# A change to a kernel

A Trainium2 kernel in Tile. Each change is traced through the code before it is run; then its result is given, and at the end why.

## The inputs

From the reference program:

~~~python
D_MODEL = 2048
BATCH = 1
SEQ = 256
DEPTH = 2
GRID_W = 64
CTX_LEN = 256
GLA_HEADS = 4
GLA_DK = 256
GLA_DV = 256
GLA_KEY_W = GLA_HEADS * GLA_DK
GLA_VAL_W = GLA_HEADS * GLA_DV
GLA_GATE_RANK = 16
GLA_TAU = 16.0
GLA_CHUNK = 64
CONV_W = D_MODEL // 2
CONV_K = 3
POOL_W = D_MODEL
POOL_WINDOWS = (2, 4, 8, 16)
POOL_GROUP = POOL_W // len(POOL_WINDOWS)
E_SIZES = (GLA_KEY_W, GLA_VAL_W, GLA_GATE_RANK, GLA_GATE_RANK, GLA_KEY_W, GLA_VAL_W,
           CONV_W, CONV_W, CONV_W, CONV_W)
E_IN = sum(E_SIZES)
E_STATE_COLS = GLA_KEY_W + GLA_VAL_W + 2 * GLA_GATE_RANK
E_MIX = GLA_VAL_W + CONV_W
O_IN = 2 * POOL_W
LN_EPS = 1e-5
kernel_name = 'hybrid_gla_shortconv_pool_deepnorm_prefix'
_drawn_inputs = setup_inputs
def setup_inputs(seed: int = 0) -> dict:
    key = jax.random.key(seed)
    ks = jax.random.split(key, 20)
    ne = (DEPTH + 1) // 2
    no = DEPTH // 2
    beta = (8.0 * DEPTH) ** -0.25
    def nrm(k, shape, s):
        return jax.random.normal(k, shape, jnp.float32) * s
    return {
        'x': nrm(ks[0], (BATCH, SEQ, D_MODEL), 1.0),
        'c': nrm(ks[1], (BATCH, D_MODEL), 1.0),
        'ctx': nrm(ks[2], (BATCH, CTX_LEN, D_MODEL), 1.0),
        'c_ctx': nrm(ks[3], (D_MODEL,), 1.0),
        'w_ada': nrm(ks[4], (DEPTH, D_MODEL, 3 * D_MODEL), 0.5 * D_MODEL ** -0.5),
        'b_ada': nrm(ks[5], (DEPTH, 3 * D_MODEL), 0.02),
        'ln_g': 1.0 + nrm(ks[6], (DEPTH, D_MODEL), 0.02),
        'ln_b': nrm(ks[7], (DEPTH, D_MODEL), 0.02),
        'w_in_e': nrm(ks[8], (ne, D_MODEL, E_IN), D_MODEL ** -0.5),
        'w_gate_f': nrm(ks[9], (ne, GLA_GATE_RANK, GLA_KEY_W), GLA_GATE_RANK ** -0.5),
        'b_gate_f': nrm(ks[10], (ne, GLA_KEY_W), 0.1),
        'w_gate_b': nrm(ks[11], (ne, GLA_GATE_RANK, GLA_KEY_W), GLA_GATE_RANK ** -0.5),
        'b_gate_b': nrm(ks[12], (ne, GLA_KEY_W), 0.1),
        'gla_norm_w': 1.0 + nrm(ks[13], (ne, GLA_DV), 0.02),
        'conv_w': nrm(ks[14], (ne, CONV_K, CONV_W), CONV_K ** -0.5),
        'w_out_e': nrm(ks[15], (ne, E_MIX, D_MODEL), beta * E_MIX ** -0.5),
        'w_in_o': nrm(ks[16], (no, D_MODEL, O_IN), D_MODEL ** -0.5),
        'w_pool': nrm(ks[17], (no, len(POOL_WINDOWS), POOL_GROUP, POOL_GROUP), POOL_GROUP ** -0.5),
        'pool_scale': 1.0 + nrm(ks[18], (no, POOL_W), 0.02),
        'w_out_o': nrm(ks[19], (no, POOL_W, D_MODEL), beta * POOL_W ** -0.5),
    }
def setup_inputs(seed=0):
    import zlib
    import numpy as np
    out = dict(_drawn_inputs(seed))
    spreads = {}
    factors = {'ctx': 6.51,
     'c_ctx': 8.0,
     'b_ada': 6.833,
     'w_gate_f': 8.0,
     'b_gate_f': 8.0,
     'w_gate_b': 8.0,
     'b_gate_b': 8.0,
     'gla_norm_w': 48.163,
     'pool_scale': 49.293}
    for name, (base, spread) in spreads.items():
        noise = np.random.default_rng([zlib.crc32(name.encode()), seed]).standard_normal(out[name].shape)
        drawn = base * np.exp(spread * noise) if base else spread * noise
        out[name] = jnp.asarray(drawn.astype(out[name].dtype))
    for name, factor in factors.items():
        out[name] = (out[name] * factor).astype(out[name].dtype)
    return out
~~~

## The kernel

This version passes the check below. Parts that the changes do not touch are left out, as marked.

~~~python
# ... lines 1 to 5 stand in the diff
from concourse.masks import make_identity
from concourse._compat import with_exitstack
F32 = mybir.dt.float32
F32R = mybir.dt.float32r
I32 = mybir.dt.int32
AF = mybir.ActivationFunctionType
ALU = mybir.AluOpType
AX = mybir.AxisListType
PSUM = bass.MemoryType.PSUM
P = 128
# ... lines 16 to 28 stand in the diff
    tc: tile.TileContext,
    x: bass.AP,
    c: bass.AP,
    ctx_in: bass.AP,
    c_ctx: bass.AP,
# ... lines 34 to 50 left out
):
    nc = tc.nc
    names = {}
    def nm(s):
        names[s] = names.get(s, 0) + 1
        return f"{s}_{names[s]}"
    cpool = ctx.enter_context(tc.tile_pool(name="cpool", bufs=1))
    wraw = ctx.enter_context(tc.tile_pool(name="wraw", bufs=4))
    whp = ctx.enter_context(tc.tile_pool(name="whp", bufs=4))
    wlp = ctx.enter_context(tc.tile_pool(name="wlp", bufs=4))
# ... lines 61 to 66 stand in the diff
        return s4p.tile(shape, dt, tag="s4", name=nm(name))
    def mp(shape, name="mp"):
        return mpp.tile(shape, F32, tag="mp", name=nm(name))
    def acc_bank(name="acc"):
        return accp.tile([P, 512], F32, tag="acc", name=nm(name))
# ... lines 72 to 74 left out
    def small(shape, name):
        return smp.tile(shape, F32, tag=name, name=nm(name))
    x0, cx0, o0 = x[0], ctx_in[0], out[0]
    ident = const([P, P], F32, "ident")
    make_identity(nc, ident)
    def load_unit(src, k0, nk, n0, nw=512):
        r = raw_tile([P, nk, nw])
        nc.sync.dma_start(
# ... lines 83 to 139 stand in the diff
        nk = 2048 // nw
        for k0 in range(0, KT, nk):
            r = load_unit(w_ada[layer], k0, nk, n0, nw)
            for j in range(nk):
                kt = k0 + j
                g = kt % 4
                nc.tensor.matmul(
                    out=ps[32 * g : 32 * g + 32, :], lhsT=sil[:, kt, :], rhs=r[:, j, :],
# ... lines 148 to 157 stand in the diff
        red = small([P, 4, 2], "red")
        nc.vector.tensor_reduce(
            out=red[:, :n, :], in_=pt.rearrange("p q (g v) -> p q v g", g=4)[:, :, 0:2, :], axis=AX.X, op=ALU.add
        )
        b = bias.unsqueeze(2).to_broadcast([P, n, 2])
# ... lines 163 to 169 left out
    for q in range(4):
        uxh.append(slot([P, 4, SEQ], F32R, "uxh"))
        uxl.append(slot([P, 4, SEQ], F32R, "uxl"))
        uch.append(slot([P, 4, SEQ], F32R, "uch"))
        ucl.append(slot([P, 4, SEQ], F32R, "ucl"))
    def utile(m, kt):
        hs, ls = (uxh, uxl) if m < 2 else (uch, ucl)
# ... lines 177 to 202 stand in the diff
                nc.tensor.transpose(out=px[:, 256 + t * P : 256 + (t + 1) * P], in_=cs[:, t, j * P : (j + 1) * P], identity=ident)
            ux, uc = u[:, kt % 2, 0:256], u[:, kt % 2, 256:512]
            nc.scalar.activation(ux, px[:, 0:256], AF.Identity, bias=shT[:, kt, 0:1], scale=scT[:, kt, 0:1])
            nc.vector.tensor_scalar(
                out=uc, in0=px[:, 256:512], scalar1=scT[:, kt, 1:2], scalar2=shT[:, kt, 1:2], op0=ALU.mult, op1=ALU.add
# ... lines 208 to 213 left out
            if i == 3:
                pr = mp([P, 512], "pr")
                for g in range(4):
                    kk = kt - 3 + g
                    nc.tensor.matmul(
                        out=pr[32 * g : 32 * g + 32, :], lhsT=wr[:, kk, :], rhs=quad_u[kk // 2][:, kk % 2, :],
                        start=True, stop=True,
                    )
                if q == 0:
# ... lines 223 to 241 stand in the diff
            try:
                budget -= next(bg[0])
            except StopIteration:
                bg.pop(0)
# ... lines 246 to 264 stand in the diff
            try:
                next(ada_bg[0])
                n -= 1
            except StopIteration:
                ada_bg.pop(0)
    def ada_acc_gen(layer, n0, hold):
        ps = mp([P, 512], "adl")
        for k0 in range(0, KT, 4):
            r = load_unit(w_ada[layer], k0, 4, n0)
            for j in range(4):
                nc.tensor.matmul(
                    out=ps[32 * j : 32 * j + 32, :], lhsT=sil[:, k0 + j, :], rhs=r[:, j, :],
                    start=k0 == 0, stop=k0 == KT - 4)
            if k0 < KT - 4:
# ... lines 279 to 297 stand in the diff
                if not hold:
                    yield
            ada_to_cols(hold[0], 512, dst[:, 4 * nb : 4 * nb + 4, :], bias[:, 4 * nb : 4 * nb + 4], one)
            yield
    LEVELS = (1, 2, 4, 8, 16, 32)
# ... lines 303 to 323 left out
    ones = const([P, P], F32, "ones")
# ... lines 325 to 330 left out
    def to_channels(nat, dst, use_act):
        n = len(dst) * 4
        for ct in range(0, n, 2):
            pt = mp([P, 2, SEQ], "nT")
# ... lines 335 to 345 left out
    def kt_gen():
        yield from to_channels(knat[0:2], kTx, True)
        yield from to_channels(knat[2:4], kTc, False)
    gates = {}
    def gate_gen():
# ... lines 351 to 395 stand in the diff
                    go = g[:, 2 * half : 2 * half + 2, :]
                    eo = e[:, 2 * half : 2 * half + 2, :]
                    for i in range(2):
                        gi, xi, ei, ci = go[:, i, :], xin[:, i, :], eo[:, i, :], cin[:, i, :]
                        if d == 0:
# ... lines 401 to 404 left out
                        else:
                            nc.vector.tensor_tensor_scan(
                                out=gi[:, ::-1], data0=rst64, data1=xi[:, ::-1], initial=0.0, op0=ALU.mult, op1=ALU.add)
                            nc.vector.tensor_tensor_scan(
                                out=ei, data0=ones[:, 0:1].to_broadcast([P, 256]), data1=ci, initial=0.0, op0=ALU.mult, op1=ALU.add)
                    nc.vector.tensor_tensor(out=eo, in0=eo, in1=cin, op=ALU.subtract)
                    yield 1800
                nc.scalar.activation(e, e, AF.Exp, scale=-1.0 / TAU)
                nc.vector.tensor_tensor(out=e, in0=e, in1=kTc[hp], op=ALU.mult)
# ... lines 414 to 453 stand in the diff
    ybl = [None, None]
    gs = {}
    def gla_gen(hp):
        gf, kcf = gates[hp]["f"]
        gb, kcb = gates[hp]["b"]
# ... lines 459 to 468 left out
        def scores(xk, xq):
            ps = mp([P, 4, P], "ps")
# ... lines 471 to 477 left out
        ps = scores(kt_, qt)
        nc.vector.tensor_tensor(out=S, in0=ps, in1=two_i.unsqueeze(1).to_broadcast([P, 4, P]), op=ALU.mult)
        yield 700
        for m in LEVELS:
# ... lines 482 to 500 left out
            ps = scores(xk, xq)
# ... lines 502 to 519 left out
        ps = mp([P, 4, P], "p64")
# ... lines 521 to 532 left out
        def scale(t, s, n, w=1):
            sl = t[:, :, 64 * n : 64 * (n + w)]
# ... lines 535 to 539 left out
        ps = mp([P, 4, P], "pcr")
# ... lines 541 to 557 left out
        for h in range(2):
            ps = mp([P, 2, SEQ], "pcx")
# ... lines 560 to 571 left out
        for t in range(2):
# ... lines 573 to 583 left out
            rstd = rsqrt(ssq, 1.0 / 256.0)
            for h in range(2):
                nc.vector.scalar_tensor_tensor(
                    out=y[:, t, h * 256 : (h + 1) * 256], in0=po[:, h, :], scalar=rstd[:, h : h + 1],
                    in1=gs[hp][:, t, h * 256 : (h + 1) * 256], op0=ALU.mult, op1=ALU.mult)
            pt = mp([P, 4, P], "yT")
            for q in range(4):
                nc.tensor.transpose(out=pt[:, q, :], in_=y[:, t, q * P : (q + 1) * P], identity=ident)
# ... lines 592 to 605 stand in the diff
        gs[nb] = slot([P, 2, 512], F32, "gs")
        def f(m, a):
            nc.scalar.activation(gs[nb][:, m, :], a, AF.Silu)
            v = gs[nb][:, m, :].rearrange("p (h n) -> p h n", h=2)
            nc.vector.tensor_tensor(out=v, in0=v, in1=gw.unsqueeze(1).to_broadcast([P, 2, 256]), op=ALU.mult)
# ... lines 611 to 617 stand in the diff
    for i in range(2):
        n0 = i * 512
        u = slot([P, 2, 512], F32, "ca")
        g = slot([P, 2, 512], F32, "cg")
# ... lines 622 to 630 left out
        for c2 in range(0, 4, 2):
# ... lines 632 to 638 left out
            for j in range(2):
                ct = i * 4 + c2 + j
# ... lines 641 to 644 left out
                nc.vector.scalar_tensor_tensor(out=d4[:, :, 1:64], in0=u4[:, :, 0:63], scalar=cwT[0][:, ct : ct + 1], in1=d4[:, :, 1:64], op0=ALU.mult, op1=ALU.add)
                nc.vector.scalar_tensor_tensor(out=d4[:, :, 0:63], in0=u4[:, :, 1:64], scalar=cwT[2][:, ct : ct + 1], in1=d4[:, :, 0:63], op0=ALU.mult, op1=ALU.add)
            dd = cv[:, c2 : c2 + 2, :]
            nc.vector.tensor_tensor(out=dd, in0=pp, in1=dd, op=ALU.mult)
# ... lines 649 to 684 stand in the diff
        i = (kt % 8) // 4
        s = slice(m * P, (m + 1) * P)
        return h[i][:, kt % 4, s], l[i][:, kt % 4, s]
    def res0(nb):
        r = slot([P, 2, 512], F32, "xr")
        nc.gpsimd.dma_start(r, x0[:, nb * 512 : (nb + 1) * 512].rearrange("(t p) n -> p t n", p=P))
# ... lines 691 to 725 stand in the diff
        return t
    def x1_gen():
        for nb in range(4):
            for row, op in ((ln_g[0], ALU.mult), (ln_b[0], ALU.add)):
# ... lines 730 to 750 stand in the diff
        for c2 in range(0, 4, 2):
            pt = mp([P, 2, SEQ], "zT")
            for j in range(2):
                for m in range(2):
# ... lines 755 to 757 left out
        tt = nc.vector.tensor_tensor
# ... lines 759 to 785 left out
        tt(out=zl, in0=z, in1=zh.bitcast(F32), op=ALU.subtract)
# ... lines 787 to 792 left out
        accs = [acc_bank("pacc") for _ in range(2)]
# ... lines 794 to 796 left out
        gemm(w_pool[0, g], 0, (0,), range(2), getz, accs, budget=B)
# ... lines 798 to 803 left out
        for c2 in range(0, 4, 2):
            pt = mp([P, 2, SEQ], "y1T")
# ... lines 806 to 808 left out
            s2 = slice(c2, c2 + 2)
            nc.scalar.copy(yh[:, s2, :], pt)
            tt(out=yl[:, s2, :], in0=pt, in1=yh[:, s2, :].bitcast(F32), op=ALU.subtract)
    def getu_o(m, kt):
        s = slice(m * P, (m + 1) * P)
        return y1h[kt // 4][:, kt % 4, s], y1l[kt // 4][:, kt % 4, s]
# ... lines 815 to 831 stand in the diff
def kernel(**inputs):
    import numpy as _np
    import concourse.bacc as _bacc
    import concourse.tile as _tile
# ... lines 836 to 839 left out
    for name in _INS:
        a = _np.ascontiguousarray(inputs[name])
        arrays[f"in_{name}_dram"] = a
        args.append(nc.dram_tensor(f"in_{name}_dram", a.shape, _mybir.dt.from_np(a.dtype), kind="ExternalInput").ap())
    for i, (shape, dtype) in enumerate(_OUTS):
        dt = _mybir.dt.from_np(_np.dtype(dtype))
        args.append(nc.dram_tensor(f"out_{i}_dram", shape, dt, kind="ExternalOutput").ap())
# ... lines 847 to 851 left out
~~~

## The check

Each version is built for the chip and then run in the instruction-level simulator with its race detector on. The run must end, and the outputs must be finite and agree with the reference within bounds. A version can fail by a data race, a semaphore race, a deadlock, NaN or inf, wrong values, a read of memory that it has not written, or a refusal by the build. The simulator fills memory that was never written with NaN and refuses most reads of bytes that still belong to an earlier tile. Tile gives a tile its slot at its first write; tiles of one tag take their slots in the order in which the code first writes them, while other ready work may be reordered; a deadlock over slots is found when the kernel is built.

## Change 1, to the kernel above

~~~diff
--- before.py
+++ after.py
@@ -1,5 +1,5 @@
 import math
-from contextlib import ExitStack
+from contextlib import ExitStack, contextmanager
 import concourse.bass as bass
 import concourse.tile as tile
 from concourse import mybir
@@ -16,13 +16,28 @@
 D = 2048
 KT = D // P
 SEQ = 256
-NSLOT = 32
+NSLOT = 31
 TAU = 16.0
 EPS = 1e-5
 ALPHA = math.sqrt(2.0)
-ADA_V = 2.0
-ADA_X = 0.7
-ADA_1 = 0.3
+ADA_V = 2.5
+ADA_X = 0.8
+ADA_1 = 0.45
+LA_LOAD = 2
+FILLS = {8: [(0, (0, 1))]}
+FILL_PRIO = 2000
+SPLIT_PRIO = 200
+SPLIT_PRIO0 = 0
+XC_PRIO = 0
+SPLIT_0 = 2
+ADA_ENG = ("g", "g", "v", "v")
+WIDE_E = 2
+WIDE_1 = 2
+WIDE_O = 2
+B_V = 4000
+B_X = 3000
+LA_SPLIT = 1
+STAGES = (1, 1, 2, 2, 2, 2, 2, 2, 2)
 @with_exitstack
 def kernel_body(
     ctx: ExitStack,
@@ -61,6 +76,13 @@
     s4p = ctx.enter_context(tc.tile_pool(name="s4p", bufs=NSLOT))
     accp = ctx.enter_context(tc.tile_pool(name="accp", bufs=4, space=PSUM))
     mpp = ctx.enter_context(tc.tile_pool(name="mpp", bufs=4, space=PSUM))
+    @contextmanager
+    def prio(offset):
+        old = tc.cur_priority
+        tc.cur_priority = max(0, old + offset)
+        start = tc.cur_priority
+        yield
+        tc.cur_priority = old + tc.cur_priority - start
     def const(shape, dt, name):
         return cpool.tile(shape, dt, tag=name, name=name)
     def slot(shape, dt=F32, name="s"):
@@ -83,57 +105,98 @@
             r, src[k0 * P : (k0 + nk) * P, n0 : n0 + nw].rearrange("(k p) n -> p k n", p=P)
         )
         return r
-    def split_unit(r, nk):
+    def split_unit(r, nk, wide=False):
         parts = []
         for j in range(0, nk, 2):
             w = min(2, nk - j)
-            h = whp.tile([P, w, 512], F32R, tag="wh", name=nm("wh"))
-            l = wlp.tile([P, w, 512], F32R, tag="wl", name=nm("wl"))
+            if wide:
+                h, l = slot([P, w, 512], F32R, "swh"), slot([P, w, 512], F32R, "swl")
+            else:
+                h = whp.tile([P, w, 512], F32R, tag="wh", name=nm("wh"))
+                l = wlp.tile([P, w, 512], F32R, tag="wl", name=nm("wl"))
             nc.scalar.copy(h, r[:, j : j + w, :])
             nc.vector.tensor_tensor(out=l, in0=r[:, j : j + w, :], in1=h.bitcast(F32), op=ALU.subtract)
             for i in range(w):
                 parts.append((h[:, i, :], l[:, i, :]))
         return parts
+    specs = []
+    wide = set()
+    n0_done = [False]
+    wst = {"l": 0, "s": 0, "u": 0}
+    wraws, wparts = {}, {}
+    def w_ahead(nl, ns):
+        top = len(specs)
+        while wst["s"] < min(top, wst["u"] + ns):
+            w_load(wst["s"] + 1)
+            i = wst["s"]
+            with prio(-SPLIT_PRIO if n0_done[0] else -SPLIT_PRIO0):
+                wparts[i] = split_unit(wraws.pop(i), specs[i][2], i in wide)
+            wst["s"] = i + 1
+        w_load(min(top, wst["u"] + nl))
+    def w_load(n):
+        while wst["l"] < n:
+            i = wst["l"]
+            wraws[i] = load_unit(*specs[i])
+            wst["l"] = i + 1
+    def w_next(spec, nl=None, ns=None):
+        i = wst["u"]
+        assert specs[i][1:] == spec[1:], (specs[i], spec)
+        w_ahead(1 + (LA_LOAD if nl is None else nl), 1 + (LA_SPLIT if ns is None else ns))
+        wst["u"] = i + 1
+        return wparts.pop(i)
     def mm3(acc, u, w, start, stop):
         (uh, ul), (wh, wl) = u, w
         nc.tensor.matmul(out=acc, lhsT=uh, rhs=wh, start=start, stop=False)
         nc.tensor.matmul(out=acc, lhsT=uh, rhs=wl, start=False, stop=False)
         nc.tensor.matmul(out=acc, lhsT=ul, rhs=wh, start=False, stop=stop)
-    rows1 = slot([P, P], F32, "rows1")
-    rows2 = slot([40, P], F32, "rows2")
+    rows0 = slot([32, P], F32, "rows0")
+    rows1 = slot([96, P], F32, "rows1")
+    rows2 = slot([8, P], F32, "rows2")
     crow = slot([32, P], F32, "crow")
     def as_rows(ap1d):
         return ap1d.rearrange("(k p) -> k p", p=P)
     nc.sync.dma_start(crow[0:16, :], as_rows(c[0]))
-    nc.sync.dma_start(crow[16:32, :], as_rows(c_ctx))
-    nc.gpsimd.dma_start(rows1[0:32, :], as_rows(b_ada[0, 0 : 2 * D]))
-    nc.gpsimd.dma_start(rows1[32:64, :], as_rows(b_ada[1, 0 : 2 * D]))
-    nc.gpsimd.dma_start(rows1[64:80, :], as_rows(ln_g[0]))
-    nc.gpsimd.dma_start(rows1[80:96, :], as_rows(ln_b[0]))
-    nc.gpsimd.dma_start(rows1[96:104, :], as_rows(b_gate_f[0]))
-    nc.gpsimd.dma_start(rows1[104:112, :], as_rows(b_gate_b[0]))
-    nc.gpsimd.dma_start(rows1[112:120, :], as_rows(conv_w[0, 0]))
-    nc.gpsimd.dma_start(rows1[120:128, :], as_rows(conv_w[0, 1]))
-    nc.gpsimd.dma_start(rows2[0:8, :], as_rows(conv_w[0, 2]))
-    nc.gpsimd.dma_start(rows2[8:24, :], as_rows(b_ada[0, 2 * D : 3 * D]))
-    nc.gpsimd.dma_start(rows2[24:40, :], as_rows(b_ada[1, 2 * D : 3 * D]))
+    nc.scalar.dma_start(crow[16:32, :], as_rows(c_ctx))
+    xcs = {}
+    def load_xc(k0, n, q=nc.sync):
+        w, n0 = n * P, k0 * P
+        with prio(-XC_PRIO):
+            xc = slot([P, 4, w], F32, "xc")
+            q.dma_start(xc[:, 0:2, :], x0[:, n0 : n0 + w].rearrange("(t p) n -> p t n", p=P))
+            q.dma_start(xc[:, 2:4, :], cx0[:, n0 : n0 + w].rearrange("(t p) n -> p t n", p=P))
+        return xc
+    nc.scalar.dma_start(rows0, as_rows(b_ada[0, 0 : 2 * D]))
+    xcs[0] = load_xc(0, STAGES[0], nc.scalar)
+    nc.gpsimd.dma_start(rows1[0:32, :], as_rows(b_ada[1, 0 : 2 * D]))
+    nc.gpsimd.dma_start(rows1[32:48, :], as_rows(ln_g[0]))
+    nc.gpsimd.dma_start(rows1[48:64, :], as_rows(ln_b[0]))
+    nc.gpsimd.dma_start(rows1[64:72, :], as_rows(b_gate_f[0]))
+    nc.gpsimd.dma_start(rows1[72:80, :], as_rows(b_gate_b[0]))
+    nc.gpsimd.dma_start(rows1[80:88, :], as_rows(conv_w[0, 0]))
+    nc.gpsimd.dma_start(rows1[88:96, :], as_rows(conv_w[0, 1]))
+    nc.gpsimd.dma_start(rows2, as_rows(conv_w[0, 2]))
     sil = const([P, KT, 32], F32, "sil")
     nc.vector.memset(sil, 0.0)
     pc = mp([P, 32], "pc")
     nc.tensor.transpose(out=pc, in_=crow, identity=ident[:32, :32])
-    nc.scalar.activation(sil[:, :, 0], pc[:, 0:16], AF.Silu)
-    nc.scalar.activation(sil[:, :, 1], pc[:, 16:32], AF.Silu)
-    colT = const([P, 168], F32, "colT")
-    pc1 = mp([P, 168], "pc1")
-    nc.tensor.transpose(out=pc1[:, 0:128], in_=rows1, identity=ident)
-    nc.tensor.transpose(out=pc1[:, 128:168], in_=rows2, identity=ident[:40, :40])
-    nc.vector.tensor_copy(colT, pc1)
+    nc.scalar.activation(sil[:, :, 0:2], pc.rearrange("p (v k) -> p k v", v=2), AF.Silu)
+    colT = const([P, 136], F32, "colT")
     bT = [colT[:, 0:32], colT[:, 32:64]]
     lngT, lnbT = colT[:, 64:80], colT[:, 80:96]
     bgT = [colT[:, 96:104], colT[:, 104:112]]
     cwT = [colT[:, 112:120], colT[:, 120:128], colT[:, 128:136]]
-    bgtT = [colT[:, 136:152], colT[:, 152:168]]
-    wr = slot([P, KT, 32], F32, "wr")
+    def cols_0():
+        pc0 = mp([P, 32], "pc0")
+        nc.tensor.transpose(out=pc0, in_=rows0, identity=ident[:32, :32])
+        nc.vector.tensor_copy(colT[:, 0:32], pc0)
+    def cols_1():
+        pc1 = mp([P, 104], "pc1")
+        nc.tensor.transpose(out=pc1[:, 0:96], in_=rows1, identity=ident[:96, :96])
+        nc.tensor.transpose(out=pc1[:, 96:104], in_=rows2, identity=ident[:8, :8])
+        nc.vector.tensor_copy(colT[:, 32:136], pc1)
+    wr_acc = slot([P, 1024], F32, "wr_acc")
+    wr = wr_acc[:, 0:512].rearrange("p (k n) -> p k n", n=32)
+    r_acc = wr_acc[:, 512:1024]
     nc.gpsimd.dma_start(wr, w_in_e[0][:, D : D + 32].rearrange("(k p) n -> p k n", p=P))
     def ada_cols(layer, n0, nw, fill=None):
         ps = mp([P, nw], "ada")
@@ -148,10 +211,11 @@
                     start=kt < 4, stop=kt >= KT - 4,
                 )
         return ps
+    arow_ins = []
     def ada_to_cols(ps, nw, dst, bias, one):
         n = nw // P
         a = small([P, 512], "arow")
-        nc.scalar.copy(a[:, :nw], ps)
+        arow_ins.append(nc.scalar.copy(a[:, :nw], ps))
         pt = mp([P, n, P], "adaT")
         for q in range(n):
             nc.tensor.transpose(out=pt[:, q, :], in_=a[:, q * P : (q + 1) * P], identity=ident)
@@ -177,26 +241,67 @@
         s = slice((m % 2) * P, (m % 2) * P + P)
         return hs[kt // 4][:, kt % 4, s], ls[kt // 4][:, kt % 4, s]
     knat = [slot([P, 1024], F32, "knat") for _ in range(4)]
-    r_acc = slot([P, 512], F32, "r_acc")
+    W_E, W_P, W_OE, W_OO, W_O = w_in_e[0], w_pool[0], w_out_e[0], w_out_o[0], w_in_o[0]
+    k0 = 0
+    for n in STAGES:
+        for nb in range(2):
+            specs.append((W_E, k0, n, nb * 512))
+        k0 += n
+        for nb, qs in FILLS.get(k0, ()):
+            for q in qs:
+                specs.append((W_E, 4 * q, 4, 1024 + nb * 512))
+            wide.update(range(len(specs) - len(qs), len(specs)))
+    def block(src, n0, quads=range(4)):
+        for q in quads:
+            specs.append((src, 4 * q, 4, n0))
+    OE_ORDER = [(0, (2, 3)), (1, (2, 3)), (0, (0, 1)), (1, (0, 1)), (2, (2, 3, 0, 1)), (3, (2, 3, 0, 1))]
+    OO_ORDER = [(nb, (0, 1, 2, 3)) for nb in range(4)]
+    def widen(n):
+        wide.update(range(len(specs) - n, len(specs)))
+    filled = [[q for f in FILLS.values() for nb, qs in f if nb == n for q in qs] for n in range(2)]
+    V_Q = [[q for q in range(4) if q not in filled[n]] for n in range(2)]
+    for nb in range(2):
+        block(W_E, 1024 + nb * 512, V_Q[nb])
+    for nb in range(2):
+        block(W_E, 2080 + nb * 512)
+    for nb in range(2):
+        block(W_E, 3104 + nb * 512)
+    for i in range(2):
+        for n0 in (5152, 6176, 7200, 4128):
+            block(W_E, n0 + i * 512)
+    for nb, qs in OE_ORDER:
+        block(W_OE, nb * 512, qs)
+    widen(WIDE_E)
+    for g in range(4):
+        block(W_O, g * 512)
+        if g == 0:
+            widen(WIDE_1)
+        block(W_O, D + g * 512)
+        block(W_P[g], 0, (0,))
+    for nb, qs in OO_ORDER:
+        block(W_OO, nb * 512, qs)
+    widen(WIDE_O)
     quad_u = []
-    kt = 0
-    for w in (128, 128, 256, 512, 512, 512):
-        n = w // P
-        k0, n0 = kt, kt * P
-        xs = slot([P, 2, w], F32, "xs")
-        cs = slot([P, 2, w], F32, "cs")
-        nc.sync.dma_start(xs, x0[:, n0 : n0 + w].rearrange("(t p) n -> p t n", p=P))
-        nc.sync.dma_start(cs, cx0[:, n0 : n0 + w].rearrange("(t p) n -> p t n", p=P))
+    def stage_u(k0, n):
+        w, n0 = n * P, k0 * P
+        xc = xcs.pop(k0, None)
+        if xc is None:
+            xc = load_xc(k0, n)
+        xs, cs = xc[:, 0:2, :], xc[:, 2:4, :]
         ps_sc = ada_cols(0, D + n0, w)
+        if k0 == 0:
+            cols_0()
+        if k0 == 4:
+            cols_1()
+            gate_weights()
         ada_to_cols(ps_sc, w, scT[:, k0 : k0 + n, :], bT[0][:, 16 + k0 : 16 + k0 + n], True)
         ps_sh = ada_cols(0, n0, w)
         ada_to_cols(ps_sh, w, shT[:, k0 : k0 + n, :], bT[0][:, k0 : k0 + n], False)
-        raws = [load_unit(w_in_e[0], k0, n, nb * 512) for nb in range(2)]
         for j in range(n):
             kt = k0 + j
             if kt % 2 == 0:
-                u = slot([P, 2, 512], F32, "u")
-                quad_u.append(u)
+                quad_u.append(slot([P, 2, 512], F32, "u"))
+            u = quad_u[-1]
             px = mp([P, 512], "px")
             for t in range(2):
                 nc.tensor.transpose(out=px[:, t * P : (t + 1) * P], in_=xs[:, t, j * P : (j + 1) * P], identity=ident)
@@ -223,19 +328,61 @@
                     nc.vector.tensor_copy(r_acc, pr)
                 else:
                     nc.vector.tensor_tensor(out=r_acc, in0=pr, in1=r_acc, op=ALU.add)
+    def stage_k(k0, n):
         for nb in range(2):
-            parts = split_unit(raws[nb], n)
-            accs = [acc_bank("kacc") for _ in range(4)]
-            for j in range(n):
-                for m in range(4):
-                    mm3(accs[m], utile(m, k0 + j), parts[j], j == 0, j == n - 1)
+            parts = w_next((W_E, k0, n, nb * 512), 0, 0)
             for m in range(4):
+                acc = acc_bank("kacc")
+                for j in range(n):
+                    mm3(acc, utile(m, k0 + j), parts[j], j == 0, j == n - 1)
                 dst = knat[m][:, nb * 512 : (nb + 1) * 512]
                 if k0 == 0:
-                    nc.scalar.copy(dst, accs[m])
+                    nc.scalar.copy(dst, acc)
                 else:
-                    nc.vector.tensor_tensor(out=dst, in0=accs[m], in1=dst, op=ALU.add)
-        kt = k0 + n
+                    nc.vector.tensor_tensor(out=dst, in0=acc, in1=dst, op=ALU.add)
+    wps = []
+    def gate_weights():
+        for d, wg in enumerate((w_gate_f, w_gate_b)):
+            w0 = slot([96, 1024], F32, "wg")
+            nc.vector.memset(w0, 0.0)
+            for b in range(3):
+                nc.scalar.dma_start(w0[32 * b + 16 * d : 32 * b + 16 * d + 16, :], wg[0])
+            wp = slot([96, 1024], F32R, "wp")
+            nc.scalar.copy(wp, w0)
+            nc.vector.tensor_tensor(out=wp[32:64, :], in0=w0[32:64, :], in1=wp[32:64, :].bitcast(F32), op=ALU.subtract)
+            wps.append(wp)
+    vnat = []
+    def v_fill(nb, qs):
+        parts = [w_next((W_E, 4 * q, 4, 1024 + nb * 512), 0, 0) for q in qs]
+        if not vnat:
+            vnat.extend(slot([P, 1024], F32, "vnat") for _ in range(4))
+        with prio(FILL_PRIO):
+            for m in range(4):
+                acc = acc_bank("vfill")
+                for i, q in enumerate(qs):
+                    for j in range(4):
+                        mm3(acc, utile(m, 4 * q + j), parts[i][j], i == 0 and j == 0, i == len(qs) - 1 and j == 3)
+                dst = vnat[m][:, nb * 512 : (nb + 1) * 512]
+                if qs[0] == filled[nb][0]:
+                    nc.scalar.copy(dst, acc)
+                else:
+                    nc.vector.tensor_tensor(out=dst, in0=acc, in1=dst, op=ALU.add)
+    prev, k0 = None, 0
+    for n in STAGES:
+        w_ahead(2, SPLIT_0 if prev else 0)
+        stage_u(k0, n)
+        if prev:
+            stage_k(*prev)
+            for f in FILLS.get(sum(prev), ()):
+                v_fill(*f)
+        elif SPLIT_0:
+            with tc.issue_after(arow_ins[1].ins):
+                w_ahead(2, 2)
+        prev = (k0, n)
+        k0 += n
+    n0_done[0] = True
+    w_ahead(4, 2)
+    stage_k(*prev)
     bg = []
     def pump(budget):
         while budget > 0 and bg:
@@ -246,19 +393,34 @@
     def drain(gen=None):
         while bg and (gen is None or gen in bg):
             pump(1e9 if gen is None else 1)
+    def tick(budget):
+        pump(budget)
+        ada_credit[0] += ada_credit[1]
+        pump_ada(int(ada_credit[0]))
+        ada_credit[0] -= int(ada_credit[0])
     def gemm(src, n0, quads, ms, getu, accs, first=True, last=True, budget=0.0):
         for qi, q in enumerate(quads):
-            r = load_unit(src, 4 * q, 4, n0)
-            parts = split_unit(r, 4)
+            parts = w_next((src, 4 * q, 4, n0))
             for m in ms:
                 for j in range(4):
                     mm3(accs[m], getu(m, 4 * q + j), parts[j],
                         first and qi == 0 and j == 0, last and qi == len(quads) - 1 and j == 3)
-            pump(budget)
-            ada_credit[0] += ada_credit[1]
-            pump_ada(int(ada_credit[0]))
-            ada_credit[0] -= int(ada_credit[0])
+            tick(budget)
+    def gemm_by_tile(src, n0, quads, getu, accs, done, group, budget=0.0):
+        for g0 in range(0, len(quads), group):
+            qs = quads[g0 : g0 + group]
+            parts = [w_next((src, 4 * q, 4, n0), LA_LOAD, max(0, min(group - 1 - i, LA_SPLIT))) for i, q in enumerate(qs)]
+            for m in range(2):
+                for i, q in enumerate(qs):
+                    for j in range(4):
+                        mm3(accs[m], getu(m, 4 * q + j), parts[i][j], g0 + i == 0 and j == 0, g0 + i == len(quads) - 1 and j == 3)
+                if g0 + group >= len(quads):
+                    done(m)
+            for _ in qs:
+                tick(budget)
     ada_credit = [0.0, 0.0]
+    def ENG(names):
+        return [{"v": nc.vector, "g": nc.gpsimd}[n] for n in names]
     ada_bg = []
     def pump_ada(n):
         while n > 0 and ada_bg:
@@ -279,19 +441,59 @@
                 yield
         hold.append(ps)
         yield
-    def spread_cols(cols):
-        dst = []
+    def ada_rows_gen(layer, dst, engs):
         for nb in range(4):
             if nb % 2 == 0:
                 dst.append(slot([P, 2, 512], F32, "gt"))
-            a = small([P, 4, P], "arow")
-            for i in range(4):
-                nc.vector.tensor_scalar(out=a[:, i, :], in0=ident, scalar1=cols[:, 4 * nb + i, 0:1], scalar2=None, op0=ALU.mult)
-            pb = mp([P, 512], "gtb")
-            nc.tensor.matmul(out=pb, lhsT=ones, rhs=a.rearrange("p a b -> p (a b)"), start=True, stop=True)
-            nc.vector.tensor_copy(dst[nb // 2][:, nb % 2, :], pb)
-        return dst
-    def ada_cols_gen(layer, n0, dst, bias, one):
+            g = dst[nb // 2][:, nb % 2, :]
+            n0 = 2 * D + nb * 512
+            nc.gpsimd.dma_start(g, b_ada[layer : layer + 1, n0 : n0 + 512].to_broadcast([P, 512]))
+            a = small([P, 512], "aacc1")
+            for k0 in range(0, KT, 4):
+                ada_accum(load_unit(w_ada[layer], k0, 4, n0), k0, a, engs)
+                if k0 == KT - 4:
+                    yield
+                    pb = mp([P, 512], "gtb")
+                    nc.tensor.matmul(out=pb, lhsT=ones, rhs=a, start=True, stop=True)
+                    nc.vector.tensor_tensor(out=g, in0=pb, in1=g, op=ALU.add)
+                yield
+    def ada_accum(r, k0, a, engs):
+        e = engs[(k0 // 4) % len(engs)]
+        if k0 == 0 and e is nc.gpsimd:
+            e.memset(a, 0.0)
+        for j in range(4):
+            sc = sil[:, k0 + j, 0:1]
+            if k0 + j == 0 and e is nc.vector:
+                e.tensor_scalar(out=a, in0=r[:, j, :], scalar1=sc, scalar2=None, op0=ALU.mult)
+            else:
+                e.scalar_tensor_tensor(out=a, in0=r[:, j, :], scalar=sc, in1=a, op0=ALU.mult, op1=ALU.add)
+    def ada_cols_gen(layer, n0, dst, bias, one, engs=None):
+        if engs:
+            acc = [slot([P, 2, 512], F32, "aacc") for _ in range(2)]
+            for nb in range(4):
+                for k0 in range(0, KT, 4):
+                    ada_accum(load_unit(w_ada[layer], k0, 4, n0 + nb * 512), k0, acc[nb // 2][:, nb % 2, :], engs)
+                    yield
+            yield
+            ps = mp([P, 512], "adaS")
+            for nb in range(4):
+                nc.tensor.matmul(out=ps[32 * nb : 32 * nb + 32, :], lhsT=ones[:, 0:32], rhs=acc[nb // 2][:, nb % 2, :], start=True, stop=True)
+            a = small([P, 512], "arow")
+            nc.scalar.copy(a, ps)
+            yield
+            pt = mp([P, 4, P], "adaT")
+            for q in range(4):
+                nc.tensor.transpose(out=pt[:, q, :], in_=a[:, q * P : (q + 1) * P], identity=ident)
+            src = pt.rearrange("p q (n v) -> p n q v", n=4)[:, :, :, 0]
+            d = dst.rearrange("p (n q) v -> p n q v", n=4)[:, :, :, 0]
+            b = bias.rearrange("p (n q) -> p n q", n=4)
+            if one:
+                nc.vector.scalar_tensor_tensor(out=d, in0=src, scalar=1.0, in1=b, op0=ALU.add, op1=ALU.add)
+            else:
+                nc.vector.tensor_tensor(out=d, in0=src, in1=b, op=ALU.add)
+            yield
+        if engs:
+            return
         for nb in range(4):
             hold = []
             for _ in ada_acc_gen(layer, n0 + nb * 512, hold):
@@ -351,45 +553,36 @@
         pr = mp([96, 512], "rsel")
         nc.tensor.matmul(out=pr, lhsT=sel, rhs=r_acc, start=True, stop=True)
         rp = slot([96, 512], F32R, "rp")
-        nc.scalar.copy(rp, pr)
+        ins = nc.scalar.copy(rp, pr)
         nc.vector.tensor_tensor(out=rp[64:96, :], in0=pr[64:96, :], in1=rp[64:96, :].bitcast(F32), op=ALU.subtract)
-        wps = []
-        for d, wg in enumerate((w_gate_f, w_gate_b)):
-            w0 = slot([96, 1024], F32, "wg")
-            nc.vector.memset(w0, 0.0)
-            for b in range(3):
-                nc.gpsimd.dma_start(w0[32 * b + 16 * d : 32 * b + 16 * d + 16, :], wg[0])
-            wp = slot([96, 1024], F32R, "wp")
-            nc.scalar.copy(wp, w0)
-            nc.vector.tensor_tensor(out=wp[32:64, :], in0=w0[32:64, :], in1=wp[32:64, :].bitcast(F32), op=ALU.subtract)
-            wps.append(wp)
+        with tc.issue_after(ins.ins):
+            load = nc.scalar.preload_act_table_set("natural_log_exp_and_others")
         yield 2000
         for hp in range(2):
             res = {}
             for d in range(2):
                 pt = []
+                g = slot([P, 4, SEQ], F32, "G")
+                e = slot([P, 4, SEQ], F32, "E")
                 for half in range(2):
                     a = slot([P, 2, 512], F32, "ga")
-                    pzs = []
                     for i in range(2):
-                        ct = hp * 4 + half * 2 + i
+                        ci = half * 2 + i
+                        ct = hp * 4 + ci
                         pz = mp([P, 512], "pz")
-                        pzs.append(pz)
                         nc.tensor.matmul(out=pz, lhsT=wps[d][:, ct * P : (ct + 1) * P], rhs=rp, start=True, stop=True)
-                        nc.scalar.activation(a[:, i, :], pz, AF.Abs, bias=bgT[d][:, ct : ct + 1], scale=1.0)
+                        bias = bgT[d][:, ct : ct + 1]
+                        with tc.issue_after(load.ins):
+                            nc.scalar.activation(a[:, i, :], pz, AF.Abs, bias=bias, scale=1.0)
+                        for dst, sl in ((g, slice(0, 256)), (e, slice(256, 512))):
+                            nc.vector.tensor_scalar(out=dst[:, ci, :], in0=pz[:, sl], scalar1=bias, scalar2=0.0, op0=ALU.add, op1=ALU.min)
                     nc.scalar.activation(a, a, AF.Exp, scale=-1.0)
                     nc.scalar.activation(a, a, AF.Ln, bias=1.0, scale=1.0)
-                    for i in range(2):
-                        ct = hp * 4 + half * 2 + i
-                        b = small([P, 512], "arow")
-                        nc.vector.tensor_scalar(
-                            out=b, in0=pzs[i], scalar1=bgT[d][:, ct : ct + 1], scalar2=0.0, op0=ALU.add, op1=ALU.min
-                        )
-                        nc.vector.tensor_tensor(out=a[:, i, :], in0=a[:, i, :], in1=b, op=ALU.subtract)
+                    h2 = slice(2 * half, 2 * half + 2)
+                    nc.vector.tensor_tensor(out=a[:, :, 0:256], in0=a[:, :, 0:256], in1=g[:, h2, :], op=ALU.subtract)
+                    nc.vector.tensor_tensor(out=a[:, :, 256:512], in0=a[:, :, 256:512], in1=e[:, h2, :], op=ALU.subtract)
                     pt.append(a)
                     yield 2500
-                g = slot([P, 4, SEQ], F32, "G")
-                e = slot([P, 4, SEQ], F32, "E")
                 for half in range(2):
                     xin = pt[half][:, :, 0:256]
                     cin = pt[half][:, :, 256:512]
@@ -414,40 +607,38 @@
                 res["fb"[d]] = (g, e)
                 yield 1200
             gates[hp] = res
-    W_E = w_in_e[0]
-    gtT0 = const([P, KT, 2], F32, "gtT0")
-    gtT1 = const([P, KT, 2], F32, "gtT1")
     scT1 = const([P, KT, 2], F32, "scT1")
     shT1 = const([P, KT, 2], F32, "shT1")
-    ada_bg.append(ada_cols_gen(0, 2 * D, gtT0, bgtT[0], False))
-    ada_bg.append(ada_cols_gen(1, D, scT1, bT[1][:, 16:32], True))
-    ada_bg.append(ada_cols_gen(1, 0, shT1, bT[1][:, 0:16], False))
+    ada_bg.append(ada_cols_gen(1, D, scT1, bT[1][:, 16:32], True, ENG(ADA_ENG[0])))
+    ada_bg.append(ada_cols_gen(1, 0, shT1, bT[1][:, 0:16], False, ENG(ADA_ENG[1])))
+    gt0, gt1 = [], []
+    ada_bg.append(ada_rows_gen(0, gt0, ENG(ADA_ENG[2])))
     ada_credit[1] = ADA_V
     for _ in kt_gen():
         pass
-    vnat = [slot([P, 1024], F32, "vnat") for _ in range(4)]
+    if not vnat:
+        vnat.extend(slot([P, 1024], F32, "vnat") for _ in range(4))
     gg = gate_gen()
     bg.append(gg)
     for nb in range(2):
         accs = [acc_bank("vacc") for _ in range(4)]
-        gemm(W_E, 1024 + nb * 512, range(4), range(4), utile, accs, budget=8000)
+        gemm(W_E, 1024 + nb * 512, V_Q[nb], range(4), utile, accs, budget=B_V)
         for m in range(4):
             dst = vnat[m][:, nb * 512 : (nb + 1) * 512]
-            if m % 2:
+            if len(V_Q[nb]) < 4:
+                nc.vector.tensor_tensor(out=dst, in0=accs[m], in1=dst, op=ALU.add)
+            else:
                 nc.scalar.copy(dst, accs[m])
-            else:
-                nc.vector.tensor_copy(dst, accs[m])
     qT = [slot([P, 4, SEQ], F32, "qT") for _ in range(2)]
     def x_block(n0, evac, budget):
         accs = [acc_bank("xacc") for _ in range(2)]
         gemm(W_E, n0, range(4), range(2), utile, accs, budget=budget)
         for m in range(2):
             evac(m, accs[m])
-    drain(gg)
     ada_credit[1] = ADA_X
     for nb in range(2):
         qn = slot([P, 2, 512], F32, "qn")
-        x_block(2080 + nb * 512, lambda m, a: nc.scalar.activation(qn[:, m, :], a, AF.Copy, scale=1.0 / 16.0), 2500)
+        x_block(2080 + nb * 512, lambda m, a: nc.scalar.activation(qn[:, m, :], a, AF.Copy, scale=1.0 / 16.0), B_X)
         for _ in to_channels([qn[:, 0, :], qn[:, 1, :]], [qT[nb]], False):
             pass
     ybh = [None, None]
@@ -592,14 +783,22 @@
             nc.scalar.copy(ybh[hp][:, :, isl], pt)
             nc.vector.tensor_tensor(out=ybl[hp][:, :, isl], in0=pt, in1=ybh[hp][:, :, isl].bitcast(F32), op=ALU.subtract)
             yield 2000
-    eps_t = const([P, 1], F32, "eps_t")
-    nc.vector.memset(eps_t, EPS)
     def rsqrt(v, scale):
         w = v.shape[-1]
-        a = small([P, w], f"rs{w}")
-        nc.scalar.activation(a, v, AF.Ln, bias=eps_t, scale=scale)
-        nc.scalar.activation(a, a, AF.Exp, scale=-0.5)
-        return a
+        a, t, y = (small([P, w], f"rs{n}{w}") for n in "aty")
+        tt, ts = nc.vector.tensor_tensor, nc.vector.tensor_scalar
+        ts(out=a, in0=v, scalar1=scale, scalar2=EPS, op0=ALU.mult, op1=ALU.add)
+        ts(out=t.bitcast(I32), in0=a.bitcast(I32), scalar1=1, scalar2=None, op0=ALU.logical_shift_right)
+        ts(out=y.bitcast(I32), in0=t.bitcast(I32), scalar1=-1.0, scalar2=1597463007.0, op0=ALU.mult, op1=ALU.add)
+        for _ in range(3):
+            if w == 1:
+                nc.vector.scalar_tensor_tensor(out=t, in0=y, scalar=a, in1=y, op0=ALU.mult, op1=ALU.mult)
+            else:
+                tt(out=t, in0=y, in1=y, op=ALU.mult)
+                tt(out=t, in0=t, in1=a, op=ALU.mult)
+            ts(out=t, in0=t, scalar1=-0.5, scalar2=1.5, op0=ALU.mult, op1=ALU.add)
+            tt(out=y, in0=y, in1=t, op=ALU.mult)
+        return y
     gw = const([P, 256], F32, "gw")
     nc.gpsimd.dma_start(gw, gla_norm_w[0:1, :].to_broadcast([P, 256]))
     def gb_evac(nb):
@@ -611,7 +810,7 @@
         return f
     bg.append(gla_gen(0))
     bg.append(gla_gen(1))
-    B = 5000
+    B = B_X
     for nb in range(2):
         x_block(3104 + nb * 512, gb_evac(nb), B)
     yah, yal = [], []
@@ -649,36 +848,34 @@
             nc.scalar.copy(yh[:, c2 : c2 + 2, :], dd)
             nc.vector.tensor_tensor(out=yl[:, c2 : c2 + 2, :], in0=dd, in1=yh[:, c2 : c2 + 2, :].bitcast(F32), op=ALU.subtract)
     drain()
-    def ln_blocks(src, quads, getu, res, gt, budget):
-        st = [cst[m] for m in range(2)]
-        rt = [None] * 4
-        for n2 in range(0, 4, 2):
-            accs = {nb: [acc_bank("oacc") for _ in range(2)] for nb in (n2, n2 + 1)}
-            half = len(quads) // 2
-            if quads[0] != 0:
-                order = [(n2, quads[:half]), (n2 + 1, quads[:half]), (n2, quads[half:]), (n2 + 1, quads[half:])]
-            else:
-                order = [(n2, quads), (n2 + 1, quads)]
-            for nb, qs in order:
-                last = qs[-1] == quads[-1]
-                gemm(src, nb * 512, qs, range(2), getu, accs[nb], first=qs[0] == quads[0], last=last, budget=budget)
-                if not last:
-                    continue
+    def ln_blocks(src, order, getu, res, gt, budget, after):
+        rt, accs, seen = {}, {}, {}
+        def add(nb, m):
+            if nb not in rt:
                 rt[nb] = res(nb)
+            t = small([P, 512], "arow")
+            nc.vector.tensor_tensor(out=t, in0=accs[nb][m], in1=gt[nb // 2][:, nb % 2, :], op=ALU.mult)
+            r = rt[nb][:, m, :]
+            nc.vector.scalar_tensor_tensor(out=r, in0=r, scalar=ALPHA, in1=t, op0=ALU.mult, op1=ALU.add)
+            nc.vector.bn_stats(out=cst[m][:, nb, :], in_=r)
+        def done(m):
+            add(order[-1][0], m)
+            mv = small([P, 2], "mv")
+            nc.vector.bn_aggr(out=mv, in_=cst[m])
+            after(m, rt, mv[:, 0:1], rsqrt(mv[:, 1:2], 1.0))
+        for nb, qs in order[:-1]:
+            if nb not in accs:
+                accs[nb] = [acc_bank("oacc") for _ in range(2)]
+                seen[nb] = 0
+            gemm(src, nb * 512, qs, range(2), getu, accs[nb], first=seen[nb] == 0, last=seen[nb] + len(qs) == 4, budget=budget)
+            seen[nb] += len(qs)
+            if seen[nb] == 4:
                 for m in range(2):
-                    g = gt[nb // 2][:, nb % 2, :]
-                    t = slot([P, 512], F32, "ty")
-                    nc.vector.tensor_tensor(out=t, in0=accs[nb][m], in1=g, op=ALU.mult)
-                    r = rt[nb][:, m, :]
-                    nc.vector.scalar_tensor_tensor(out=r, in0=r, scalar=ALPHA, in1=t, op0=ALU.mult, op1=ALU.add)
-                    nc.vector.bn_stats(out=st[m][:, nb, :], in_=r)
-        mr = []
-        for m in range(2):
-            mv = small([P, 2], "mv")
-            nc.vector.bn_aggr(out=mv, in_=st[m])
-            rs = rsqrt(mv[:, 1:2], 1.0)
-            mr.append((mv[:, 0:1], rs))
-        return rt, mr
+                    add(nb, m)
+        nb, qs = order[-1]
+        accs[nb] = [acc_bank("oacc") for _ in range(2)]
+        gemm_by_tile(src, nb * 512, qs, getu, accs[nb], done, 4)
+        return rt
     cst = [const([P, 4, 6], F32, f"cst{m}") for m in range(2)]
     def getu_e(m, kt):
         h, l = (ybh, ybl) if kt < 8 else (yah, yal)
@@ -691,35 +888,33 @@
         return r
     pump_ada(1000)
     ada_credit[1] = 0.0
-    gt0 = spread_cols(gtT0)
-    rt, mr = ln_blocks(w_out_e[0], (2, 3, 0, 1), getu_e, res0, gt0, B)
     A1 = const([P, KT], F32, "A1")
     B1 = const([P, KT], F32, "B1")
     nc.vector.tensor_tensor(out=A1, in0=lngT, in1=scT1[:, :, 0], op=ALU.mult)
     nc.vector.tensor_tensor(out=B1, in0=lnbT, in1=scT1[:, :, 0], op=ALU.mult)
     nc.vector.tensor_tensor(out=B1, in0=B1, in1=shT1[:, :, 0], op=ALU.add)
     u1h, u1l = [], []
-    for nb in range(4):
-        for m in range(2):
-            nc.vector.tensor_scalar(
-                out=rt[nb][:, m, :], in0=rt[nb][:, m, :], scalar1=mr[m][0], scalar2=mr[m][1], op0=ALU.subtract, op1=ALU.mult)
-        u1h.append(slot([P, 4, SEQ], F32R, "u1h"))
-        u1l.append(slot([P, 4, SEQ], F32R, "u1l"))
-        uf = slot([P, 4, SEQ], F32, "uf")
-        for c2 in range(0, 4, 2):
-            pt = mp([P, 2, SEQ], "xT")
-            for j in range(2):
-                for m in range(2):
-                    nc.tensor.transpose(out=pt[:, j, m * P : (m + 1) * P], in_=rt[nb][:, m, (c2 + j) * P : (c2 + j + 1) * P], identity=ident)
-            for j in range(2):
-                kt = 4 * nb + c2 + j
-                if j == 0:
-                    nc.scalar.activation(uf[:, c2 + j, :], pt[:, j, :], AF.Identity, bias=B1[:, kt : kt + 1], scale=A1[:, kt : kt + 1])
+    def to_u1(m, rt, mean, rstd):
+        ms = slice(m * P, (m + 1) * P)
+        for nb in range(4):
+            if m == 0:
+                u1h.append(slot([P, 4, SEQ], F32R, "u1h"))
+                u1l.append(slot([P, 4, SEQ], F32R, "u1l"))
+            r = rt[nb][:, m, :]
+            nc.vector.tensor_scalar(out=r, in0=r, scalar1=mean, scalar2=rstd, op0=ALU.subtract, op1=ALU.mult)
+            pt = mp([P, 4, P], "xT")
+            for j in range(4):
+                nc.tensor.transpose(out=pt[:, j, :], in_=r[:, j * P : (j + 1) * P], identity=ident)
+            uf = slot([P, 4, P], F32, "uf")
+            for j in range(4):
+                kt = 4 * nb + j
+                if j % 2:
+                    nc.scalar.activation(uf[:, j, :], pt[:, j, :], AF.Identity, bias=B1[:, kt : kt + 1], scale=A1[:, kt : kt + 1])
                 else:
-                    nc.vector.tensor_scalar(out=uf[:, c2 + j, :], in0=pt[:, j, :], scalar1=A1[:, kt : kt + 1], scalar2=B1[:, kt : kt + 1], op0=ALU.mult, op1=ALU.add)
-            s2 = slice(c2, c2 + 2)
-            nc.scalar.copy(u1h[nb][:, s2, :], uf[:, s2, :])
-            nc.vector.tensor_tensor(out=u1l[nb][:, s2, :], in0=uf[:, s2, :], in1=u1h[nb][:, s2, :].bitcast(F32), op=ALU.subtract)
+                    nc.vector.tensor_scalar(out=uf[:, j, :], in0=pt[:, j, :], scalar1=A1[:, kt : kt + 1], scalar2=B1[:, kt : kt + 1], op0=ALU.mult, op1=ALU.add)
+            nc.scalar.copy(u1h[nb][:, :, ms], uf)
+            nc.vector.tensor_tensor(out=u1l[nb][:, :, ms], in0=uf, in1=u1h[nb][:, :, ms].bitcast(F32), op=ALU.subtract)
+    rt = ln_blocks(W_OE, OE_ORDER, getu_e, res0, gt0, B, to_u1)
     def bcast_row(row, nb):
         t = slot([P, 512], F32, "row")
         nc.gpsimd.dma_start(t, row[nb * 512 : (nb + 1) * 512].unsqueeze(0).to_broadcast([P, 512]))
@@ -730,21 +925,24 @@
                 t = bcast_row(row, nb)
                 nc.vector.tensor_tensor(out=rt[nb], in0=rt[nb], in1=t.unsqueeze(1).to_broadcast([P, 2, 512]), op=op)
                 yield 1200
-    bg.append(x1_gen())
-    ada_bg.append(ada_cols_gen(1, 2 * D, gtT1, bgtT[1], False))
+    ada_bg.append(ada_rows_gen(1, gt1, ENG(ADA_ENG[3])))
     ada_credit[1] = ADA_1
     B = 2500
-    W_O = w_in_o[0]
     def getu_1(m, kt):
         s = slice(m * P, (m + 1) * P)
         return u1h[kt // 4][:, kt % 4, s], u1l[kt // 4][:, kt % 4, s]
     def o_block(n0, evac):
         accs = [acc_bank("xacc") for _ in range(2)]
+        if n0 == 0:
+            gemm_by_tile(W_O, n0, range(4), getu_1, accs, lambda m: evac(m, accs[m]), 4, budget=B)
+            return
         gemm(W_O, n0, range(4), range(2), getu_1, accs, budget=B)
         for m in range(2):
             evac(m, accs[m])
     y1h, y1l = [], []
     for g in range(4):
+        if g == 1:
+            bg.append(x1_gen())
         xp = slot([P, 2, 512], F32, "xp")
         o_block(g * 512, lambda m, a: nc.scalar.copy(xp[:, m, :], a))
         X = slot([P, 4, SEQ], F32, "X1")
@@ -815,17 +1013,19 @@
     drain()
     pump_ada(1000)
     ada_credit[1] = 0.0
-    gt1 = spread_cols(gtT1)
-    lg = [bcast_row(ln_g[1], nb) for nb in range(4)]
-    lb = [bcast_row(ln_b[1], nb) for nb in range(4)]
-    rt2, mr2 = ln_blocks(w_out_o[0], (0, 1, 2, 3), getu_o, lambda nb: rt[nb], gt1, B)
+    lgb = []
     for nb in range(4):
-        for m in range(2):
-            mean, rs = mr2[m]
-            r = rt2[nb][:, m, :]
-            nc.vector.scalar_tensor_tensor(out=r, in0=r, scalar=mean, in1=lg[nb], op0=ALU.subtract, op1=ALU.mult)
-            nc.vector.scalar_tensor_tensor(out=r, in0=r, scalar=rs, in1=lb[nb], op0=ALU.mult, op1=ALU.add)
+        t = slot([P, 2, 512], F32, "lgb")
+        for i, row in enumerate((ln_g, ln_b)):
+            nc.gpsimd.dma_start(t[:, i, :], row[1:2, nb * 512 : (nb + 1) * 512].to_broadcast([P, 512]))
+        lgb.append(t)
+    def finish(m, rt, mean, rstd):
+        for nb in range(4):
+            r = rt[nb][:, m, :]
+            nc.vector.scalar_tensor_tensor(out=r, in0=r, scalar=mean, in1=lgb[nb][:, 0, :], op0=ALU.subtract, op1=ALU.mult)
+            nc.vector.scalar_tensor_tensor(out=r, in0=r, scalar=rstd, in1=lgb[nb][:, 1, :], op0=ALU.mult, op1=ALU.add)
             nc.sync.dma_start(o0[m * P : (m + 1) * P, nb * 512 : (nb + 1) * 512], r)
+    ln_blocks(W_OO, OO_ORDER, getu_o, lambda nb: rt[nb], gt1, B, finish)
 _INS = ['x', 'c', 'ctx', 'c_ctx', 'w_ada', 'b_ada', 'ln_g', 'ln_b', 'w_in_e', 'w_gate_f', 'b_gate_f', 'w_gate_b',
         'b_gate_b', 'gla_norm_w', 'conv_w', 'w_out_e', 'w_in_o', 'w_pool', 'pool_scale', 'w_out_o']
 _OUTS = [((1, 256, 2048), 'float32')]
~~~

### Trace

1. Hunks in order.
- Constants: `NSLOT` 32 to 31, `STAGES`, `FILLS`, wide counts, budgets.
- `prio` shifts `tc.cur_priority`.
- `split_unit(wide)` uses "s4" slots; `specs`/`w_ahead`/`w_load`/`w_next` form a weight queue over `wraw`, `whp`, `wlp`.
- `rows0/1/2`, `xc`, `colT` 136 wide, `cols_0`, `cols_1`; `wr_acc` joins `wr` and `r_acc`.
- `stage_u`, `stage_k`, `gate_weights`, `v_fill`; k is accumulated one tile at a time in `accp`.
- `gemm` through `w_next`; new `gemm_by_tile`, `tick`.
- `ada_rows_gen`, `ada_accum`, engine form of `ada_cols_gen` (slots "aacc", "gt", small "aacc1").
- Gate: `g` and `e` hold the minimum term; table preload.
- `drain(gg)` removed; `rsqrt` by bit trick on VectorE.
- `ln_blocks` with callbacks, `to_u1`, `finish`, `lgb`.

2. Does the queue order equal the consumption order? `STAGES` sums to 16. After k0 = 8 the queue has (W_E, 0, 4, 1024) and (W_E, 4, 4, 1024). `FILLS.get(sum(prev), ())` fires with prev = (6, 2), after `stage_k(6, 2)`, when `utile` covers kt 0 to 7. `V_Q` = [2,3] and [0..3], matching `gemm(..., V_Q[nb], ...)`. Order 2080, 3104, conv, `W_OE`, then per g `W_O`, `W_O`+D, pool, then `W_OO`. The conv calls are in left-out lines; `assert specs[i][1:] == spec[1:]` guards them, and no printed line contradicts.

3. Can `whp` (4 slots) lock? A four-row unit takes two tiles. `w_next` for unit i splits i and i+1: 2 + 2 = 4, with unit i-1's matmuls already written, so its release does not depend on the newcomer. In `gemm_by_tile`, four units are collected before any matmul. `widen(2)` sends units 2 and 3 to slots, so units 0 and 1 fill exactly 4. Lookahead is `max(0, min(group - 1 - i, LA_SPLIT))`: 1, 1, 1, 0, so nothing past unit 3 is split early. First trip: unit 0 was already split by the previous gemm; the same count. Raw tiles: at most one unsplit weight unit remains past the split ones, out of 4. Closed.

4. Do 31 slots lock in the first stages? At the fill: `wr_acc` 1, ux/uc 12 (q = 3 unwritten, so unslotted), `knat` 4, `wp` 2, one `u` = 20; the two wide units take 8, giving 28. `vnat` wants 4, so the fourth waits. The wide tiles release when tile m = 3's matmuls finish; those need only an acc bank, and four tiles have four banks. No cycle. Stage (14, 2): 1 + 16 + 4 + 2 + 4 + two `u` + `xc` = 30. It fits.

5. V phase, gate and `aacc`: base ux/uc 16, kTx/kTc 4 (taken as slots; their line is left out), `vnat` 4, `wp` 2 = 26. Tick 1 adds `rp`, `ga`, `G`, `E`, then `aacc` = 31. Tick 2 wants the second `ga`: 32. Could the wait be circular? `uch[0]` and `ucl[0]` release after V unit index 2 (q = 0 of the second block). Ada raws up to tick 2 number 2 + 3 = 5, all accumulating into the first `aacc`, which has its slot, so raw slots move, and unit 2's load stands ahead of them. Then 30. Tick 3 adds `ga`, `G`, `E` after two `ga` go: 31; unit index 3 releases two more; tick 4's `ga` and second `aacc` make 31. By then `w_next` at index 3 has loaded the whole V remainder. It resolves.

6. Q phase, without `drain(gg)`. After four ticks: ux 8, kT 3, `vnat` 4, `wp` 1, `rp` 1, G/E 8, `ga` 2 = 27; `qn` and `qT` bring 29. The first "aacc" pair is near release (15 + 3 steps of 20). The GLA temporaries are left out, so no total is formed there.

7. Columns: `rows1` rows 32:48 go to colT 64:80 = `lngT`, gates to 96:112, conv to 112:128, `rows2` to 128:136. `cols_0()` writes colT[:, 0:32] before the first `ada_to_cols`; `cols_1()` at k0 = 4 precedes the gate, conv and layer-1 reads. `sil[:, :, 0:2]` from "p (v k) -> p k v" gives c and c_ctx in order.

8. Accumulating ada: GpSimd memsets `a` at k0 = 0, then fuses 16 rows; VectorE begins with a multiply. All operands lie in SBUF; only the later TensorE and VectorE instructions touch PSUM, so the Trainium skill's ban on GpSimd PSUM access is kept. The ones matmul sums partitions: quadrant nb row 32·nb, element q·128 + p. The view `[:, :, :, 0]` gives k = 4·nb + q, matching dst "(n q)". Only column 0 of `scT1`/`shT1` is written, and only column 0 is read. `ada_rows_gen` leaves the sum on every partition and adds the bias already loaded into `g`; `pump_ada(1000)` finishes it before `ln_blocks`.

9. Gate: ln(1 + exp(-|z|)) minus min(z, 0). `g[:, h2, :]` holds columns 0:256, `e` the rest; both are subtracted before the scans overwrite them. Values are unchanged.

10. `rsqrt`: the shift is a raw-bit operation. Then -t + 1597463007 in fp32 rounds by at most about 64 units of a 2^23 mantissa, harmless for a seed. The Trainium skill says VectorE converts integers inexactly beyond 2^24, which costs only that. Error 3e-2, 2e-3, 5e-6, then fp32 noise after three steps. Variance plus `EPS` is positive. Finite.

11. `ln_blocks`: order 0, 1 (quads 2, 3), 0, 1 (quads 0, 1) keeps four acc banks open; nb 2 waits for nb 0's `add`, already written. `seen` makes first/last correct. `done(m)` adds the last block, so `cst[m]` holds all four before `bn_aggr`. `to_u1` normalizes `rt` before transposing; `x1_gen`, which alters `rt`, starts at g = 1. Slots: y 8, wide 8, u1 8, xr 4, `gt0` up to 2 and `uf` 1 make 31; extra `uf` waits drain through ready matmuls.

12. Space: one slot less frees 4096 bytes; "aacc1" costs 2048 times the small pool's depth, which is left out, while `gtT0`, `gtT1` and 128 bytes of `colT` go. No total can be formed.

13. Weighing: no certain fault appeared. The riskiest access is the gate's second `ga` against `aacc` at 31 slots; `V_Q[1]` starting at q = 0, which frees `uch[0]` early, closes it. Residual risk is a slot deadlock in the unprinted GLA lines, then a build refusal. The forecast is a pass.

Verdict before the run: it passes the check (chance of passing: 77 in 100).

### Result

The version was refused by the build.

~~~text
ValueError: I-1861: Engine Pool is invalid for TensorScalarPtr instruction. Must be DVE. A scalar_tensor_tensor runs only on the Vector engine (DVE), and the compiler refuses the program. Use nc.vector.scalar_tensor_tensor
  line 399, in tick: pump_ada(int(ada_credit[0]))
  line 428, in pump_ada: next(ada_bg[0])
  line 475, in ada_cols_gen: ada_accum(load_unit(w_ada[layer], k0, 4, n0 + nb * 512), k0, acc[nb // 2][:, nb % 2, :], engs)
  line 469, in ada_accum: e.scalar_tensor_tensor(out=a, in0=r[:, j, :], scalar=sc, in1=a, op0=ALU.mult, op1=ALU.add)
~~~

## Trying a fix

The message refuses the `e.scalar_tensor_tensor` at line 469 of `ada_accum`: it becomes a TensorScalarPtr instruction, for which Pool is invalid, and only DVE takes it. `ADA_ENG = ("g", "g", "v", "v")` gives the first two `ada_cols_gen` calls `nc.gpsimd`. The first unit that `tick` pumps therefore reaches that line with j = 0, just after the GpSimd memset. Step 8 of the trace checked the operands' memories, not whether the engine has the instruction. The change's new `ada_accum` sets the fault off. A repair that keeps the split between engines has to give GpSimd the multiply and the add in instructions that it has. Two `tensor_tensor` calls do so, with `sc` broadcast along the row. Setting both letters to "v" would also build, but would give up the split between engines. No other compute call in `ada_accum` goes to GpSimd except `memset`.

~~~diff
--- before.py
+++ after.py
@@ -464,5 +464,8 @@
         for j in range(4):
             sc = sil[:, k0 + j, 0:1]
-            if k0 + j == 0 and e is nc.vector:
+            if e is nc.gpsimd:
+                e.tensor_tensor(out=r[:, j, :], in0=r[:, j, :], in1=sc.to_broadcast([P, 512]), op=ALU.mult)
+                e.tensor_tensor(out=a, in0=a, in1=r[:, j, :], op=ALU.add)
+            elif k0 + j == 0 and e is nc.vector:
                 e.tensor_scalar(out=a, in0=r[:, j, :], scalar1=sc, scalar2=None, op0=ALU.mult)
             else:
~~~

GpSimd now issues only `memset` and `tensor_tensor`, all on SBUF. The product overwrites the raw row in place, which nothing else reads, so no slot or space is added. Both calls cover the same partitions, and Tile orders the product before the add. The zeroed `a` still starts the sum. The remaining risk is a fault that the refusal hid: slots in the unprinted GLA lines, the space for "aacc1", or the integer seed in `rsqrt`. A pass is likelier than not. Chance of passing: 77 in 100.

The patched version passed the check.

The pass confirms the cause. The patch cures the fault for the check: GpSimd keeps its share of the sums, and only the fused instruction goes, for two calls a row. The forecast's "GpSimd now issues only `memset` and `tensor_tensor`" holds inside `ada_accum`; the printed `nc.gpsimd.dma_start` calls go to it as well. Setting both letters to "v" was not tried, and the patched version was not run on a chip.

## Why change 1 failed

An engine takes only the instructions that it has, whatever memory it can reach; that `scalar_tensor_tensor` is VectorE's alone comes from the build's message. The Trainium skill's GPSIMD page has `tensor_tensor` run on that engine, which bears out the repair. Before the change the adaptive columns were summed by matmul, and the printed uses of the fused instruction were written `nc.vector.scalar_tensor_tensor`, so no such pair arose.

On a chip. The build refuses this version, so no program exists and nothing reaches a chip.

The trace in hindsight. Step 8 went wrong: "GpSimd memsets `a` at k0 = 0, then fuses 16 rows" was closed by memory alone, "All operands lie in SBUF". This new pair of engine and instruction needed its own legality check. The same step's "only the later TensorE and VectorE instructions touch PSUM" overlooks `nc.scalar.copy(a, ps)`, a ScalarE read of PSUM, though GpSimd still touches none.

In step 6's "15 + 3 steps of 20" the 20 is wrong. The engine form yields 16 times in the loops, then once before the matmuls, once after the copy and once at the end: 19. Step 6's list of 27 leaves out the two "aacc" slots, and it fits the state after two Q ticks, not four: by the fourth the gate generator has ended, so its `ga`, `wp` and `rp` are no longer needed.

Step 3's "at most one unsplit weight unit" is off too: `w_ahead(3, 2)` leaves one loaded beyond the split ones inside `gemm`, but at `gemm_by_tile`'s last unit, where the split lookahead is 0, two are loaded unsplit. Its "unit 0 was already split by the previous gemm" fails for the first `W_O` block: the `gemm_by_tile` before it splits nothing ahead at its end; the count of 4 still holds. None of these slips kept the patched version from passing.

To carry over. When a change moves a compute call to another engine, resolve any variable such as `e` for each caller and check that the engine takes that very instruction, not only that its operands lie in memory it can reach.
